# A change to a kernel

A Trainium2 kernel in raw Bass. Each change is traced through the code before it is run; then its result is given, and at the end why.

## The inputs

From the reference program:

~~~python
D_MODEL = 1024
BATCH = 1
SEQ = 128
DEPTH = 2
DEC_BATCH = 1
DEC_SEQ = 512
PAST_LEN = 128
GRID_W = 64
N_AB_LAYERS = (DEPTH + 1) // 2
N_CD_LAYERS = DEPTH // 2
MIX_WIDTH = D_MODEL
HEAD_DIM = 64
ROPE_THETA = 10000.0
RMS_EPS = 1e-6
Q_BLOCK = 128
CONV_W = 4
CONV_LEFT = 2
CONV_RIGHT = CONV_W - 1 - CONV_LEFT
LRU_WIDTH = MIX_WIDTH // 2
LRU_BLOCKS = 8
LRU_BW = LRU_WIDTH // LRU_BLOCKS
LRU_C = 8.0
DIFF_HEADS = (MIX_WIDTH // 2) // (2 * HEAD_DIM)
DIFF_QK = DIFF_HEADS * 2 * HEAD_DIM
DIFF_V = DIFF_HEADS * 2 * HEAD_DIM
IN_AB = 2 * LRU_WIDTH + 2 * DIFF_QK + DIFF_V
DELTA_HEADS = 4
DELTA_DK = (MIX_WIDTH // 2) // DELTA_HEADS
DELTA_DV = DELTA_DK
DELTA_WIDTH = DELTA_HEADS * DELTA_DV
DELTA_CONV_CH = 2 * DELTA_HEADS * DELTA_DK + DELTA_WIDTH
DELTA_CHUNK = 64
GQA_HEADS = (MIX_WIDTH // 2) // HEAD_DIM
GQA_KV_HEADS = 2
GQA_GROUP = GQA_HEADS // GQA_KV_HEADS
GQA_WIDTH = GQA_HEADS * HEAD_DIM
N_EXPERTS = 16
EC_CAPACITY_FACTOR = 2
EXPERT_FF = D_MODEL // 2
~~~

The reference program's inputs, by name, type and shape:

~~~text
x_prompt: float32 [1, 128, 1024]
x_sample: float32 [1, 512, 1024]
state_lru: float32 [1, 1, 2, 512]
cache_diff_k: float32 [1, 1, 128, 4, 2, 64]
cache_diff_v: float32 [1, 1, 128, 4, 128]
state_delta: float32 [1, 1, 2, 4, 128, 128]
cache_gqa_k: float32 [1, 1, 128, 2, 64]
cache_gqa_v: float32 [1, 1, 128, 2, 64]
c: float32 [1, 1024]
c_ctx: float32 [1024]
norm1_g: float32 [2, 1024]
norm2_g: float32 [2, 1024]
w_mod: float32 [2, 1024, 6144]
b_mod: float32 [2, 6144]
w_in_ab: float32 [1, 1024, 2560]
lru_conv_w: float32 [1, 4, 512]
lru_conv_b: float32 [1, 512]
lru_wa: float32 [1, 2, 8, 64, 64]
lru_ba: float32 [1, 2, 512]
lru_wi: float32 [1, 2, 8, 64, 64]
lru_bi: float32 [1, 2, 512]
lru_lam: float32 [1, 2, 512]
diff_q_gain: float32 [1, 64]
diff_k_gain: float32 [1, 64]
diff_lam: float32 [1, 4, 64]
diff_sub_gain: float32 [1, 128]
w_in_cd: float32 [1, 1024, 2832]
delta_conv_w: float32 [1, 4, 1536]
delta_a_log: float32 [1, 2, 4]
delta_dt_bias: float32 [1, 2, 4]
delta_norm_g: float32 [1, 128]
gqa_q_gain: float32 [1, 64]
gqa_k_gain: float32 [1, 64]
w_out: float32 [2, 1024, 1024]
router_w: float32 [2, 1024, 16]
exp_w1: float32 [2, 16, 1024, 512]
exp_w3: float32 [2, 16, 1024, 512]
exp_w2: float32 [2, 16, 512, 1024]
~~~

## The kernel

This version passes the check below. Parts that the changes do not touch are left out, as marked.

~~~python
from contextlib import ExitStack
import concourse.bass as bass
from concourse import mybir
F32 = mybir.dt.float32
U32 = mybir.dt.uint32
ACT = mybir.ActivationFunctionType
ALU = mybir.AluOpType
AX_X = mybir.AxisListType.X
P = 128
D = 1024
KD = D // P
NS, NP = 512, 128
# ... lines 13 to 20 left out
NE, CAPS, CAPP = 16, 64, 16
CAP = CAPS + CAPP
FF = 512
FT = FF // P
# ... lines 25 to 35 left out
    def add(self, name, pair=None):
# ... lines 37 to 49 left out
def build(nc, io, outs):
    with ExitStack() as ctx:
        def sb(name, shape, dt=F32):
            return ctx.enter_context(nc.sbuf_tensor(name, shape, dt))
        sems = {}
        def S(name):
            if name not in sems:
                sems[name] = ctx.enter_context(nc.semaphore("s_" + name))
            return sems[name]
        PSUM = ctx.enter_context(nc.psum_tensor("pairs", [P, 4, 1024], F32))
        pair_full = [S(f"pair_full{i}") for i in range(4)]
        pair_free = [S(f"pair_free{i}") for i in range(4)]
# ... lines 62 to 70 left out
        par = sb("par", [P, 784])
# ... lines 72 to 79 left out
        wr = sb("wr", [P, 2, KD, NE])
# ... lines 81 to 83 left out
        C = {n: cst[:, i, :] for i, n in enumerate(WHOLE)}
        C64 = {n: cst64[:, i, :] for i, n in enumerate(BLOCKS)}
# ... lines 86 to 97 left out
        hflat = hT[:, :, :].rearrange("p k t -> p (k t)")
# ... lines 99 to 101 left out
        dqg, dkg, gqg, gkg = (par[:, 64 * i:64 * i + 64] for i in range(4))
        dsg, dng = par[:, 256:384], par[:, 384:512]
        alog, dtb = par[:, 512:520], par[:, 520:528]
        dlam = par[:, 528:784]
# ... lines 106 to 122 left out
        def take(pe, name, pair=None):
            pair, n = units.add(name, pair)
            if n > 1:
                pe.wait_ge(pair_free[pair], n - 1)
            return PSUM[:, pair, :]
        def finish(ins, name):
            ins.then_inc(pair_full[units.of[name][0]], 1)
        def filled(eng, name):
            pair, n = units.of[name]
            eng.wait_ge(pair_full[pair], n)
            return PSUM[:, pair, :]
        def release(ins, name):
            ins.then_inc(pair_free[units.of[name][0]], 1)
        def emptied(eng, name):
            pair, n = units.of[name]
            eng.wait_ge(pair_free[pair], n)
# ... lines 139 to 143 left out
        ins = [[("in", l, c, 0) for c in order] for l, order in enumerate(((0, 1, 2, 3, 4), (4, 5, 0, 1, 2, 3)))]
# ... lines 145 to 152 left out
        for l in range(2):
            for i, c in enumerate(chunks[l]):
# ... lines 155 to 159 left out
            base = list(slot_uses)
            for s in range(6):
                slot_uses[s] += NE // 2
                slot_of["exp", l, s] = base[s]
# ... lines 164 to 188 left out
        moe_base = {}
        def setup_dma(act):
# ... lines 191 to 198 left out
            act.dma_start(par[:, :], io["params"].to_broadcast((P, 784))).then_inc(S("par_here"), 16)
# ... lines 200 to 213 left out
        def setup_gates_dma(act):
            q = S("late_here")
            for r in range(2):
                for i, w in enumerate(("lru_wa", "lru_wi")):
# ... lines 218 to 260 left out
        def setup_act(act, step):
# ... lines 262 to 264 left out
            act.activation(csil[:, :, 0:2].rearrange("p k g -> p g k"), c_cols.rearrange("p (g k) -> p g k", g=2),
                           ACT.Silu).then_inc(S("csil"), 1)
# ... lines 267 to 308 left out
        def mod_rows_pe(pe, i, pair=None):
# ... lines 310 to 322 left out
        def mod_turn_pe(pe, i, pair=None):
# ... lines 324 to 470 left out
        lb = [[hflat[:, 2560 + 0 * UW:2560 + UW], hflat[:, 2560 + UW:2560 + 2 * UW],
               hflat[:, 2560 + 2 * UW:2560 + 3 * UW], ar(7716, UW)],
# ... lines 473 to 540 left out
        def lru_dve(v, step):
            filled(v, ("pR", 0, 4, 2))
            v.wait_ge(S("u_ready"), 4)
            for i in range(9):
# ... lines 545 to 552 left out
                if i >= 1:
# ... lines 554 to 560 left out
                    r = slice(None, None, 1 if d == 0 else -1)
# ... lines 562 to 602 left out
        MOD_AT = {t: 8 + N_LRU_MODS + j for j, t in enumerate((1, 3, 5, 7, 9, 11, 13, 15, 16, 17))}
# ... lines 604 to 744 left out
        def diff_pe(pe):
# ... lines 746 to 749 left out
            for h in range(4):
                u = ("kT", h)
                ps = take(pe, u)
                c = slice(h * P, h * P + P)
# ... lines 754 to 797 left out
            for i, (t, h) in enumerate(ITS):
# ... lines 799 to 860 left out
        lg = ar(18700, NT, NE)
        affT = ar(18800, T)[0:NE, :]
        g16 = ar(19500, CAP)[0:NE, :]
        i16 = ar(19600, CAP)[0:NE, :].bitcast(U32)
        i16f = ar(19700, CAP)[0:NE, :]
        gateT = ar(19968, NE)[0:CAP, :]
        idxT = ar(19984, NE)[0:CAP, :].bitcast(U32)
# ... lines 868 to 871 left out
        def route_pe(pe, l):
            u = ("logit", l)
            ps = take(pe, u)
            for k in range(KD):
                pe.wait_ge(S("h_ready"), 16 * (2 * l + 1) + 2 * k + 2)
                pe.matmul(ps[0:NE, 0:NS], wr[:, l, k, :], hT[:, k, 0:NS], start=(k == 0), stop=(k == KD - 1))
                last = pe.matmul(ps[0:NE, NS:T], wr[:, l, k, :], hT[:, k, NS:T], start=(k == 0), stop=(k == KD - 1))
            finish(last, u)
            for t in range(NT):
# ... lines 881 to 885 left out
                if t == 0:
# ... lines 887 to 889 left out
                    for j in range(NT):
                        last = pe.transpose(ps[:, NE * j:NE * j + NE], affT[:, j * P:j * P + P], ident[0:NE, 0:NE])
# ... lines 892 to 895 left out
            for t in range(NT):
                last = pe.transpose(ps[0:NE, t * P:t * P + P], lg[:, t, :], ident)
            finish(last, u)
            def residual_rows(tiles):
                for t in tiles:
                    u = ("xr", t)
                    ps = take(pe, u)
                    for k in range(KD):
                        last = pe.transpose(ps[:, k * P:k * P + P], xT[:, k, t * P:t * P + P], ident)
                    finish(last, u)
            if l == 1:
                pe.wait_ge(S("x_half"), 24)
                for k in range(4, KD):
                    emptied(pe, ("out", 1, k))
                residual_rows((0, 1, 2))
            pe.wait_ge(S("top"), l + 1)
            u = ("gi", l)
            ps = take(pe, u)
            pe.transpose(ps[0:CAP, 0:16], g16, ident[0:NE, 0:NE])
            finish(pe.transpose(ps[0:CAP, 16:32], i16f, ident[0:NE, 0:NE]), u)
            if l == 1:
                residual_rows((3, 4))
        def beside_first_pe(pe, l):
            if l == 0:
                return
            for g in range(2):
                u = ("grow", g)
                ps = take(pe, u, 1 + g)
                for k in range(KD):
                    col = modt[:, 1, 40 + k, g:g + 1].broadcast_to((P, P))
                    last = pe.matmul(ps[:, k * P:k * P + P], col, ident, start=True, stop=True)
                finish(last, u)
        def beside_first_act(act, l):
            if l == 0:
                return
            for g in range(2):
                u = ("grow", g)
                release(copy(act, grow[:, g, :], filled(act, u)), u)
        def route_act(act, step, l):
            for t in range(NT):
                u = ("hr", l, t)
                release(copy(act, hrow[:, t, :], filled(act, u)), u)
                if t == 0:
                    act.wait_ge(S("lg_sub"), l + 1)
                    act.activation(lg, lg, ACT.Exp).then_inc(S("lg_exp"), 1)
            if l == 1:
                act.wait_ge(S("h_stored"), 32)
                for t in range(NT):
                    u = ("xr", t)
                    release(copy(act, xrow[:, t, :], filled(act, u)), u)
        def route_dve(v, step, l):
            u = ("logit", l)
            release(v.tensor_copy(affT, filled(v, u)[0:NE, 0:T]), u)
            u = ("lrow", l)
            ps = filled(v, u)[:, 0:80].rearrange("p (t e) -> p t e", e=NE)
            step(v.tensor_reduce(smx[:, 0:5], ps, AX_X, ALU.max))
            release(v.tensor_tensor(lg, ps, smx[:, 0:5].unsqueeze(2).broadcast_to((P, NT, NE)), ALU.subtract), u)
            emptied(v, u)
            mark(v).then_inc(S("lg_sub"), 1)
            v.wait_ge(S("lg_exp"), l + 1)
            step(v.tensor_reduce(smx[:, 5:10], lg, AX_X, ALU.add))
            step(v.reciprocal(smx[:, 5:10], smx[:, 5:10]))
            v.tensor_tensor(lg, lg, smx[:, 5:10].unsqueeze(2).broadcast_to((P, NT, NE)), ALU.mult)\
                .then_inc(S("aff"), 1)
            u = ("affT", l)
            release(v.tensor_copy(affT, filled(v, u)[0:NE, 0:T]), u)
            emptied(v, u)
            for (a, b), c0, rounds in ((seg[0], 0, CAPS // 8), (seg[1], CAPS, CAPP // 8)):
                for r in range(rounds):
                    c = slice(c0 + 8 * r, c0 + 8 * r + 8)
                    step(v.max(g16[:, c], affT[:, a:b]))
                    step(v.max_index(i16[:, c], g16[:, c], affT[:, a:b]))
                    step(v.match_replace(affT[:, a:b], g16[:, c], affT[:, a:b], -1.0))
            step(v.tensor_copy(i16f, i16))
            v.tensor_scalar(i16f[:, CAPS:CAP], i16f[:, CAPS:CAP], float(NS), None, ALU.add).then_inc(S("top"), 1)
            u = ("gi", l)
            ps = filled(v, u)
            step(v.tensor_copy(gateT, ps[0:CAP, 0:16]))
            release(v.tensor_copy(idxT, ps[0:CAP, 16:32]), u)
        def route_pool(g, l):
            for t in range(NT):
                emptied(g, ("hr", l, t))
            g.dma_start(DR["h", l].rearrange("(t p) d -> p t d", p=P), hrow).then_inc(S("h_stored"), 16)
        xe = [hflat[0:CAP, 1024 * i:1024 * i + 1024] for i in range(2)]
# ... lines 980 to 987 stand in the diff
                take(pe, u)
                units.uses[units.of[u][0]] -= 1
            base = list(units.uses)
            moe_base[l] = base
            def take_at(pair, i, n):
                pe.wait_ge(pair_free[pair], i * PER[pair] + (base[pair] + n))
            def gather_T(i, par):
                pe.wait_ge(S(f"gathered{par}"), (i - par) * 8 + (16 + 128 * l))
                take_at(0, i, 0)
                ps = PSUM[:, 0, :]
                for k in range(KD):
                    o = 512 * (k // 4) + CAP * (k % 4)
                    last = pe.transpose(ps[:, o:o + CAP], xe[par][:, k::KD], ident[0:CAP, 0:CAP])
                last.then_inc(pair_full[0], 1)
            def expert(i, par, nxt):
                s = 3 - 3 * par
# ... lines 1004 to 1032 stand in the diff
                                             w2[:, f, 512 * half:512 * half + 512], start=(f == 0), stop=(f == FT - 1))
                last.then_inc(pair_full[3], 1)
            gather_T(0, 0)
            beside_first_pe(pe, l)
            base[1:] = units.uses[1:]
            with pe.Fori(0, NE // 2 - 1) as i:
                expert(i * 2, 0, i * 2 + 1)
                expert(i * 2 + 1, 1, i * 2 + 2)
            expert(NE - 2, 0, NE - 1)
            expert(NE - 1, 1, None)
            for pair in range(4):
                units.uses[pair] = base[pair] + NE * PER[pair]
        def moe_act_run(act, l):
            base = moe_base[l]
            def xt(i, par):
                act.wait_ge(pair_full[0], i + (base[0] + 1))
# ... lines 1049 to 1059 stand in the diff
                act.wait_ge(S(f"y_room{par}"), (i - par) * 8 + (16 + 128 * l))
                act.activation(ye[par][:, 0:512], PSUM[0:CAP, 3, 0:512], ACT.Copy, scale=gateT[:, bass.ds(i, 1)])\
                    .then_inc(S("y_low"), 1)
            emptied(act, ("gi", l))
            xt(0, 0)
            beside_first_act(act, l)
            with act.Fori(0, NE // 2 - 1) as i:
                expert(i * 2, 0, i * 2 + 1)
                expert(i * 2 + 1, 1, i * 2 + 2)
            expert(NE - 2, 0, NE - 1)
            expert(NE - 1, 1, None)
# ... lines 1071 to 1081 stand in the diff
                                ALU.mult).then_inc(pair_free[3], 1)
            emptied(v, ("gi", l))
            with v.Fori(0, NE // 2) as i:
                expert(i * 2, 0)
                expert(i * 2 + 1, 1)
        def moe_pool(g, l):
            base = moe_base[l]
            emptied(g, ("gi", l))
            g.wait_ge(S("h_stored"), 16 * (l + 1))
            off = lambda e: bass.IndirectOffsetOnAxis(ap=idxT[:, e:e + 1], axis=0)
            def gather(e):
                if e >= 2:
                    g.wait_ge(pair_full[0], base[0] + e - 1)
                g.indirect_dma_start(xe[e % 2], None, DR["h", l], off(e)).then_inc(S(f"gathered{e % 2}"), 16)
            for e in range(3):
                gather(e)
            for e in range(NE):
                if e + 3 < NE:
                    gather(e + 3)
                g.wait_ge(pair_free[3], base[3] + e + 1)
                if e:
                    g.wait_ge(S(f"y_room{(e - 1) % 2}"), 16 * ((e - 1) // 2 + 1) + 16 + 128 * l)
                g.indirect_dma_start(DR["m", l], off(e), ye[e % 2], None, compute_op=ALU.add)\
                    .then_inc(S(f"y_room{e % 2}"), 16)
        def load_stream(sp):
            for c, s, prev in loads:
                if c[0] != "experts":
# ... lines 1109 to 1116 stand in the diff
                        sp.wait_ge(S("x_here"), 16 * NT)
                    if c == chunks[1][1]:
                        sp.wait_ge(S("m_quarter3"), 16)
                    src, n = chunk_src(c)
                    sp.dma_start(chunk(c), src.rearrange("(k p) n -> p k n", p=P)).then_inc(w_here[s], 16)
                    if c == ins[0][0]:
                        setup_late_dma(sp)
                        sp.wait_ge(S("zeroed"), 2)
                        setup_gates_dma(sp)
                    if c == wouts[c[1]][1]:
                        filled(sp, ("dyT", ST) if c[1] == 0 else ("cyT", 3))
                        sp.wait_ge(S("caches"), (48, 96)[c[1]])
                        for j in range(3):
                            load_expert(sp, c[1], 0, 0, j, False)
                else:
                    experts_stream(sp, c[1], prev)
        def load_expert(sp, l, i, par, j, wait):
# ... lines 1134 to 1140 stand in the diff
                dst, src = slots[s].rearrange("p (k n) -> p k n", n=D), w[:, bass.ds(i * FT, FT), :]
            else:
                dst, src = slots[s].unsqueeze(1), w[:, bass.ds(i, 1), :]
            sp.dma_start(dst, src).then_inc(w_here[s], 16)
        def experts_stream(sp, l, prev):
            load = lambda *a: load_expert(sp, l, *a)
            for j in sorted(range(3), key=lambda j: chunks[l].index(prev[j])):
                filled(sp, chunk_last[prev[j]])
                load(1, 1, j, False)
            with sp.Fori(1, NE // 2) as i:
                for par in range(2):
                    for j in range(3):
                        load(i * 2 + par, par, j, True)
        def gather_sum_act(act, l):
            for par in range(2):
                act.wait_ge(S(f"y_room{par}"), 16 + 128 + 128 * l)
            for pair in range(4):
                act.wait_ge(pair_free[pair], moe_base[l][pair] + NE * PER[pair])
            q = S("gqa_cache")
            act.dma_start(gk_c, io["cache_gqa_k"][0, 0].rearrange("t h d -> t (h d)")).then_inc(q, 16)
            act.dma_start(gv_c, io["cache_gqa_v"][0, 0].rearrange("t h d -> t (h d)")).then_inc(q, 16)
            for q in range(4):
                act.dma_start(rows_m[:, :, 256 * q:256 * q + 256],
                              DR["m", l][:, 256 * q:256 * q + 256].rearrange("(t p) d -> p t d", p=P))\
                    .then_inc(S(f"m_quarter{q}"), 16)
        def sum_pe(pe, l):
            un = ("nrm", 1, 0)
            acc = take(pe, un, 3)
            for k in range(KD + 3):
                if k < KD:
                    if k % 2 == 0:
                        pe.wait_ge(S(f"m_quarter{k // 2}"), 16)
                    u = ("ms", l, k)
                    ps = take(pe, u, k % 3)
                    for t in range(NT):
                        last = pe.transpose(ps[:, t * P:t * P + P], rows_m[:, t, k * P:k * P + P], ident)
                    finish(last, u)
                j = k - 3
                if j >= 0:
                    pe.wait_ge(S("sq"), 16 + j + 1)
                    for a, b in seg:
                        last = pe.matmul(acc[:, a:b], ones, sq_all[:, j, a:b], start=(j == 0), stop=(j == KD - 1))
            finish(last, un)
        mrow_out = xT[:, :, :].rearrange("p k t -> p (k t)").rearrange("p (t d) -> p t d", d=D)
        Y_TILES = {"dve": (0, 1, 4), "pool": (2, 3)}
        def y_load(act):
            for par in range(2):
                act.wait_ge(S(f"y_room{par}"), 16 + 128 + 128)
            for t in (0, 2, 1, 3, 4):
                act.dma_start(mrow_out[:, t, :], DR["m", 1][t * P:t * P + P, :]).then_inc(S(f"m_tile{t}"), 16)
        def y_rows(eng, step, tiles):
            for g in range(2):
                emptied(eng, ("grow", g))
            for t in tiles:
                eng.wait_ge(S(f"m_tile{t}"), 16)
                m = mrow_out[:, t, :]
                step(eng.tensor_tensor(m, m, grow[:, 0 if t < ST else 1, :], ALU.mult))
                eng.tensor_tensor(xrow[:, t, :], xrow[:, t, :], m, ALU.add).then_inc(S(f"y_tile{t}"), 1)
        def store_sp(sp, n_out):
            for t in (0, 2, 1, 3, 4):
                sp.wait_ge(S(f"y_tile{t}"), 1)
                dst = outs["y_sample"][0, t * P:t * P + P, :] if t < ST else outs["y_prompt"][0]
                sp.dma_start(dst, xrow[:, t, :]).then_inc(S("outputs"), 16)
            sp.wait_ge(S("outputs"), 16 * NT)
            sp.wait_ge(S("caches"), 16 * n_out)
        pad = ar(0, 12, PADW)
        gate = ar(7752, NT, 512)
        z2 = ar(10312, NT, 784)
        zq = z2[:, :, 16:528].rearrange("p t (h d) -> p t h d", d=HD)
        zk = z2[:, :, 528:656].rearrange("p t (h d) -> p t h d", d=HD)
        gqT = ar(14232, 4, T)
        gkT = ar(16792, 2, 768)
        gp = [ar(18328 + 1280 * i, 2, T) for i in range(2)]
        gaT = [ar(20888 + 1280 * i, 1280) for i in range(2)]
        upper = PSUM[:, 2:4, :].rearrange("p a b -> p (a b)")
        gturn, gres = upper[:, 0:1280], upper[:, 1536:1664]
        gscr = ar(18328, NT * 8, HD)
        kdup = ar(20888, NT, 256)
        cdup = ar(22168, 256)
        GP = [(t, m) for t in range(NT) for m in range(4)]
        TAPS = [(ct, tap) for ct in range(12) for tap in range(4)]
        cv = [hflat[:, UW * i:UW * i + UW] for i in range(3)]
# ... lines 1223 to 1298 left out
        def gqa_dve(v, step):
# ... lines 1300 to 1307 left out
            def maxes(j):
# ... lines 1309 to 1313 left out
                v.tensor_reduce(smx[:, 2 * (j % 4):2 * (j % 4) + 2], PSUM[:, 0:2, 0:n], AX_X, ALU.max, negate=True)\
# ... lines 1315 to 1345 left out
        def gqa_pe(pe):
# ... lines 1347 to 1403 left out
            pe.wait_ge(pair_free[3], units.uses[3])
# ... lines 1405 to 1421 left out
        KX = [heads(hflat[:, 1024 + 512 * d:1536 + 512 * d]) for d in range(2)]
        sdec = [heads(hflat[:, 512 * d:512 * d + 512]) for d in range(2)]
        dscr3 = hflat[:, 2048:2560]
# ... lines 1425 to 1438 left out
        neg_g = par[:, 528:568]
# ... lines 1440 to 1486 left out
        def delta_pe(pe):
# ... lines 1488 to 1520 left out
            def am(n):
                for d in range(2):
# ... lines 1523 to 1525 left out
                    for h in range(4):
                        for c in range(0, P, CK):
                            r = slice(c, c + CK)
# ... lines 1529 to 1534 left out
            for n in range(5):
                for s in range(1, 6):
                    for d in range(2):
# ... lines 1538 to 1544 left out
                        for h in range(4):
                            for c in range(0, P, CK):
                                r = slice(c, c + CK)
# ... lines 1548 to 1558 left out
                    for d in range(2):
# ... lines 1560 to 1562 left out
                        for h in range(4):
                            for c in range(0, P, CK):
                                r = slice(c, c + CK)
# ... lines 1566 to 1582 left out
                for ci in range(2):
                    r = [slice(64 * chunk_at(ci, d), 64 * chunk_at(ci, d) + 64) for d in range(2)]
# ... lines 1585 to 1641 left out
        def delta_act(act, step):
            def silu(ct):
                act.wait_ge(S("cv_tap"), 4 * ct + 4)
                act.activation(pad[:, ct, 0:UW], pad[:, ct, 0:UW], ACT.Silu).then_inc(S("cv_silu"), 1)
            for ct in range(8):
                silu(ct)
# ... lines 1648 to 1650 left out
            for ct in range(8, 12):
                silu(ct)
# ... lines 1653 to 1669 left out
            act.activation(gate, gate, ACT.Silu).then_inc(S("gate_silu"), 1)
# ... lines 1671 to 1726 left out
        def delta_dve(v, step):
            for ct in range(8):
                conv_read(v, ct)
            for j, x in enumerate((qsq, ksq)):
# ... lines 1731 to 1739 left out
            def unit_rows(tiles):
                for t in tiles:
                    for j, x in enumerate((dq, dk)):
# ... lines 1743 to 1774 left out
            for n in range(5):
                for s in range(1, 6):
                    for d in range(2):
# ... lines 1778 to 1781 left out
                        else:
                            ps = heads64(ps[:, 256:512])
                            top, low = slice(0, CK), slice(CK, P)
# ... lines 1785 to 1803 left out
                for ci in range(2):
                    for d in range(2):
                        c = chunk_at(ci, d)
                        r = slice(64 * c, 64 * c + 64)
# ... lines 1808 to 1814 left out
                    for d in range(2):
                        c = chunk_at(ci, d)
                        r = slice(64 * c, 64 * c + 64)
# ... lines 1818 to 2054 left out
        def _(sp):
            load_stream(sp)
            store_sp(sp, 6)
# ... lines 2058 to 2097 left out
~~~

## The check

Each version is built for the chip and then run in the instruction-level simulator with its race detector on. The run must end, and the outputs must be finite and agree with the reference within bounds. A version can fail by a data race, a semaphore race, a deadlock, NaN or inf, wrong values, a read of memory that it has not written, or a refusal by the build. The simulator fills memory that was never written with NaN and refuses most reads of bytes that still belong to an earlier tile.

## Change 1, to the kernel above

~~~diff
--- before.py
+++ after.py
@@ -980,8 +980,11 @@
         ye = [hflat[0:CAP, 2048 + 1024 * i:3072 + 1024 * i] for i in range(2)]
         xeT = [ar(20000 + 640 * i, 2, 4 * CAP) for i in range(2)]
         hid = [ar(21280 + 320 * i, FT, CAP) for i in range(2)]
-        slu = [hflat[:, 4096 + 80 * i:4176 + 80 * i] for i in range(2)]
-        PER = (1, 2, 2, 1)
+        slu = [hflat[:, 4096 + 320 * i:4416 + 320 * i].rearrange("p (f t) -> p f t", f=FT) for i in range(2)]
+        PER = (1, 1, 2, 1)
+        lin = [PSUM[:, 1, 0:FT * CAP].rearrange("p (f t) -> p f t", f=FT),
+               PSUM[:, 2, :].rearrange("p (h b) -> p h b", h=2)[:, :, 0:2 * CAP].rearrange("p h (f t) -> p h f t", f=2)]
+        lin_of = lambda j, f: lin[1][:, f // 2, f % 2, :] if j else lin[0][:, f, :]
         def moe_pe(pe, l):
             while units.next % 4:
                 u = ("skip", l, units.next)
@@ -1004,29 +1007,23 @@
                 w1, w3 = (slots[s + j].rearrange("p (k n) -> p k n", n=FF) for j in range(2))
                 w2 = slots[s + 2].rearrange("p (k n) -> p k n", n=D)
                 pe.wait_ge(pair_free[0], i + (base[0] + 1))
-                for j in range(2):
+                for j, w in enumerate((w1, w3)):
                     pe.wait_ge(w_here[s + j], (i - par) * 8 + 16 * (slot_of["exp", l, s + j] + 1))
-                for f in range(FT):
-                    pair = 1 + f % 2
-                    take_at(pair, i, f // 2)
-                    ps = PSUM[:, pair, :]
-                    for w, o in ((w1, 0), (w3, 512)):
+                    take_at(1 + j, i, 0)
+                    for f in range(FT):
                         for k in range(KD):
                             rhs = xeT[par][:, k // 4, CAP * (k % 4):CAP * (k % 4) + CAP]
                             for c in range(0, P, 64):
-                                last = pe.matmul(ps[c:c + 64, o:o + CAP], w[:, k, f * P + c:f * P + c + 64], rhs,
+                                last = pe.matmul(lin_of(j, f)[c:c + 64, :], w[:, k, f * P + c:f * P + c + 64], rhs,
                                                  start=(k == 0), stop=(k == KD - 1))
-                    last.then_inc(pair_full[pair], 1)
+                        if f == FT - 1 or (j, f) == (1, 1):
+                            last.then_inc(pair_full[1 + j], 1)
                 if nxt is not None:
                     gather_T(nxt, 1 - par)
                 pe.wait_ge(w_here[s + 2], (i - par) * 8 + 16 * (slot_of["exp", l, s + 2] + 1))
                 take_at(3, i, 0)
-                for f0, f1 in ((0, FT - 1), (FT - 1, FT)):
-                    if f0 == 0:
-                        pe.wait_ge(pair_free[1], i * 2 + (base[1] + 2))
-                        pe.wait_ge(pair_free[2], i * 2 + (base[2] + 1))
-                    else:
-                        pe.wait_ge(pair_free[2], i * 2 + (base[2] + 2))
+                for f0, f1 in ((0, 2), (2, FT)):
+                    pe.wait_ge(pair_free[2], i * 2 + (base[2] + f1 // 2))
                     for half in range(2):
                         for f in range(f0, f1):
                             last = pe.matmul(PSUM[0:CAP, 3, 512 * half:512 * half + 512], hid[par][:, f, :],
@@ -1049,11 +1046,8 @@
                 ps = PSUM[:, 0, :].rearrange("p (a b) -> p a b", a=2)[:, :, 0:4 * CAP]
                 act.activation(xeT[par], ps, ACT.Copy).then_inc(pair_free[0], 1)
             def expert(i, par, nxt):
-                for f in range(FT):
-                    pair = 1 + f % 2
-                    act.wait_ge(pair_full[pair], i * 2 + (base[pair] + f // 2 + 1))
-                    act.wait_ge(pair_free[pair], i * 2 + (base[pair] + f // 2))
-                    act.activation(slu[f % 2], PSUM[:, pair, 0:CAP], ACT.Silu).then_inc(S("silu"), 1)
+                act.wait_ge(pair_full[1], i + (base[1] + 1))
+                act.activation(slu[par], lin[0], ACT.Silu).then_inc(pair_free[1], 1)
                 if nxt is not None:
                     xt(nxt, 1 - par)
                 act.wait_ge(pair_full[3], i + (base[3] + 1))
@@ -1071,11 +1065,12 @@
         def moe_dve(v, l):
             base = moe_base[l]
             def expert(i, par):
-                for f in range(FT):
-                    pair = 1 + f % 2
-                    v.wait_ge(S("silu"), i * 4 + (64 * l + f + 1))
-                    v.tensor_tensor(hid[par][:, f, :], slu[f % 2], PSUM[:, pair, 512:512 + CAP], ALU.mult)\
-                        .then_inc(pair_free[pair], 1)
+                v.wait_ge(pair_free[1], i + (base[1] + 1))
+                for h in range(2):
+                    f = slice(2 * h, 2 * h + 2)
+                    v.wait_ge(pair_full[2], i * 2 + (base[2] + h + 1))
+                    v.tensor_tensor(hid[par][:, f, :], slu[par][:, f, :], lin[1][:, h], ALU.mult)\
+                        .then_inc(pair_free[2], 1)
                 v.wait_ge(pair_full[3], i + (base[3] + 1))
                 v.wait_ge(S("y_low"), i + (16 * l + 1))
                 v.tensor_scalar(ye[par][:, 512:1024], PSUM[0:CAP, 3, 512:1024], gateT[:, bass.ds(i, 1)], None,
@@ -1109,8 +1104,7 @@
                     if prev is not None:
                         if prev[0] == "experts":
                             l = prev[1]
-                            pair, n = (2, 2 * NE) if s < 2 else (3, NE)
-                            sp.wait_ge(pair_full[pair], moe_base[l][pair] + n)
+                            sp.wait_ge(pair_full[1 + s], moe_base[l][1 + s] + NE * PER[1 + s])
                         else:
                             filled(sp, chunk_last[prev])
                     if c == chunks[0][1]:
@@ -1134,7 +1128,7 @@
             base = moe_base[l]
             s = 3 - 3 * par + j
             if wait:
-                pair = 3 if j == 2 else 2
+                pair = 1 + j
                 sp.wait_ge(pair_full[pair], i * PER[pair] + (base[pair] - PER[pair]))
             w = (W1, W3, W2)[j][l]
             if j == 2:
~~~

### Trace

1. Hunks in order.
   - Hunk 1: `slu` grows from 80 to 320 columns per parity, in `hflat[:, 4096:4736]`. `PER` becomes (1, 1, 2, 1). `lin[0]` is pair 1, columns 0:320. `lin[1]` is pair 2, columns 0:160 and 512:672.
   - Hunk 2 (PE): pair 1 holds all w1 products and pair 2 all w3 products. There is one `pair_full[1]` and two `pair_full[2]` increments per expert, and the w2 waits change.
   - Hunk 3 (ACT): one Silu per expert, incrementing `pair_free[1]`. The semaphore `silu` and a WAR wait go.
   - Hunk 4 (DVE): two multiplies, each incrementing `pair_free[2]`.
   - Hunks 5 and 6 (SP): slot reuse waits name pair `1 + s` or `1 + j`.

2. Shapes. FT*CAP = 4*80 = 320 fp32, or 1280 bytes, inside one 2 KiB bank. In `lin[1]`, "(h b)" with h=2 gives two 512-column banks. The slice 0:160 splits into f=2, t=80. `lin_of(1, 3)` is `lin[1][:, 1, 1, :]`, columns 592:672. `[c:c+64, :]` leaves 64 by 80, matching 64 weight columns and an 80-column rhs. The DVE operands are all [128, 2, 80], with only one input in PSUM. The output `hid` and `slu` are SBUF fp32, both starting at partition 0. Everything is legal.

3. Do four accumulation groups in one bank destroy each other? The Trainium skill's PSUM page says `first_mm` clears written bits over the bank and the written quadrants, leaving data intact. For j=0, f=0 runs k=0..7 to its end before f=1 issues its start. Inside one k, c=0 covers quadrants 0-1 and c=64 covers quadrants 2-3, so neither clears the other. f=0's finished sums are only stored data by the time f=1 clears bits. The same holds for f=0,1 and f=2,3 of pair 2. No sum is resumed after a foreign clear.

4. Increment counts. The condition is `f == FT - 1 or (j, f) == (1, 1)`: at j=0 only f=3 fires, so pair 1 gets 1. At j=1, f=1 and f=3 fire, so pair 2 gets 2. This matches `PER`. The increments sit on matmuls, which complete in program order by the TensorE page. With b1 = base[1] and b2 = base[2]:
   - Expert 0 brings `pair_full[1]` to b1+1 and `pair_full[2]` to b2+1, then b2+2.
   - Expert 7 brings them to b1+8 and b2+15, b2+16.
   - Expert 15 brings them to b1+16 and b2+31, b2+32.
   
   ACT waits for `i + (base[1] + 1)`: b1+1, b1+8, b1+16. DVE waits for `i * 2 + (base[2] + h + 1)`: b2+1 and b2+2 at first, b2+31 and b2+32 at last. All exact.

5. Do the bases agree at l=1, where `grow` also uses pairs 1 and 2? `take(pe, u, 1 + g)` adds one use to each, then `base[1:] = units.uses[1:]` mutates the list held in `moe_base`. ACT releases both before its first Silu, through `beside_first_act`. DVE's wait `pair_free[1] >= i + base[1] + 1` therefore cannot be met by a `grow` release, because that release only reaches base[1]. Skip units take and then subtract one use, with neither finish nor release. The count holds.

6. PE refill of PSUM. `take_at(1, i, 0)` waits for `pair_free[1] >= i + b1`. At i=1 that is b1+1, the Silu of expert 0 completed. `take_at(2, i, 0)` waits for 2i+b2: at i=1, both DVE multiplies of expert 0; at i=15, b2+30. Does DVE reading pair 2 collide with PE still writing pair 2? At h=0 DVE reads columns 0:160 in the first bank while PE writes f=2,3 at 512:672 in the second. The first bank is rewritten only after both releases. ACT reads pair 1 while PE is on pair 2. No bank is shared at one time.

7. The removed ACT wait on `pair_free` protected `slu`. Can Silu i overwrite `slu[par]` while DVE still reads it for expert i-2? Before reaching expert i, ACT passed `pair_full[3] >= (i-2) + base[3] + 1`. That increment comes from the final w2 matmul of i-2, behind PE's wait `pair_free[2] >= (i-2)*2 + base[2] + 2`. That value is the second DVE multiply's completion. For i=2: DVE h=1 of expert 0, PE w2, ACT `pair_full[3]`, Silu 2. The full chain consists of waits, so the WAR is ordered.

8. `slu` RAW: DVE waits for `pair_free[1]`, incremented by the very activation that writes all 320 columns. This replaces `silu`. `hid` RAW: w2 with (0, 2) waits for b2+2i+1 and reads f=0,1; with (2, 4) it waits for b2+2i+2 and reads f=2,3. Since `f1 // 2` is 1 then 2, these are right. `hid[par]` WAR: DVE at i-2 waited for `pair_full[3]` of i-2, after all w2 reads. The w2 accumulation is split across halves, but half 0 and half 1 are different banks, with `start` only at f=0.

9. `hflat` space. Its width is KD*T = 8*640 = 5120 and the new end is 4736, so it is in bounds. `xe` ends at 2048 and `ye` at 4096. Old `hT` values in columns 4256:4736 are read by PE for the logits and `hr` transposes, all issued before expert 0; ACT's first Silu waits for a later matmul's increment. Later reuse starts after `gather_sum_act` waits for every `pair_free`; for pair 2 that is moe_base+32, covering the last `slu` read. Definitions of `grow`, `hrow` and `xrow` are left out; nothing printed puts them in 4256:4736, and `grow`, holding two 1024-column rows, cannot fit in the 864 columns after the old `slu`.

10. Deadlock around an expert. PE j=0 of i needs Silu i-1, which needs only `pair_full[1]` of i-1. ACT then does xt(nxt), whose transposes PE issues after w1 and w3 of i. PE's j=1 needs DVE i-1, which needs Silu i-1, `pair_full[2]` of i-1 and, from its preceding expert, `pair_full[3]` and `y_low` of i-2. Each points backward. `xeT[1 - par]` is rewritten after `pair_full[0]` from transposes issued behind expert i-1's matmuls. No cycle forms.

11. Weight streaming. j=0 waits for `pair_full[1] >= i + b1 - 1`; i=2 gives b1+1, expert 0's w1 all read. j=1 waits for 2i+b2-2; i=2 gives b2+2, expert 0's w3 all read. j=2 uses pair 3 at i+base[3]-1. At i=15 the values are b1+14, b2+28, base[3]+14, all expert 13's.

12. After the experts, `pair_full[1 + s]` would index past 3 for s of 3 or more. Does such a load occur? Slot assignment is left out. `experts_stream` takes `prev[j]` for `range(3)` and loads expert 1 into slots 0..2 after those chunks, while expert 0 goes to slots 3..5 with no slot wait, only behind `dyT` or `cyT` and `caches`. The old test `s < 2` else pair 3 likewise fits w1, w3, w2 in slots 0, 1, 2. That points to chunks cycling through three slots. For s=0,1,2 the thresholds are +16, +32, +16, covering expert 15's reads.

13. Remaining uses of `PER`: `units.uses[pair] = base[pair] + NE * PER[pair]` and the waits in `gather_sum_act` give 16 for pair 1, the number ACT releases. `sum_pe` then takes pairs from matching counts. The removed `silu` semaphore has no printed waiter left.

14. The riskiest new access is Silu's write of `slu[par]` without a direct wait on DVE; `act.wait_ge(pair_full[3], i + (base[3] + 1))`, together with PE's wait on `pair_free[2]`, closes it. The residual doubt is the unseen slot numbering in step 12 and unseen tenants of `hflat`. The forecast is a pass.

Verdict before the run: it passes the check (chance of passing: 90 in 100).

### Result

The version passed the check. It also gave the right result on a Trainium2 chip.

## Why change 1 passed

A near version failed with a data race:

~~~text
PsumBankConflict: PSUM bank conflict (core 0): DVE READ(pairs) and the earlier PE WRITE(pairs) both use PSUM bank 4, partitions 0-31, and nothing orders them: the earlier instruction is PE instruction #1229 and engine DVE is only synchronized with PE instructions through #1218.
Prior Instruction I-1655 :  PE Matmult out=[dt.float32@pairs_set+2208:[[4096, 64], [1, 80]]] in=[dt.float32@arena_set+20400:[[23480, 128], [1, 80]], dt.float32@arena_set+6912:[[23480, 128], [1, 64]]] start_tensor_calc=False stop_tensor_calc=False tile_size=(128, 64) tile_position=(0, 0) 
[cut]
~~~

From that version to this one:

~~~diff
--- before.py
+++ after.py
@@ -983,5 +983,7 @@
         slu = [hflat[:, 4096 + 320 * i:4416 + 320 * i].rearrange("p (f t) -> p f t", f=FT) for i in range(2)]
         PER = (1, 1, 2, 1)
-        gated = [PSUM[:, 1 + j, 0:FT * CAP].rearrange("p (f t) -> p f t", f=FT) for j in range(2)]
+        lin = [PSUM[:, 1, 0:FT * CAP].rearrange("p (f t) -> p f t", f=FT),
+               PSUM[:, 2, :].rearrange("p (h b) -> p h b", h=2)[:, :, 0:2 * CAP].rearrange("p h (f t) -> p h f t", f=2)]
+        lin_of = lambda j, f: lin[1][:, f // 2, f % 2, :] if j else lin[0][:, f, :]
         def moe_pe(pe, l):
             while units.next % 4:
@@ -1013,5 +1015,5 @@
                             rhs = xeT[par][:, k // 4, CAP * (k % 4):CAP * (k % 4) + CAP]
                             for c in range(0, P, 64):
-                                last = pe.matmul(gated[j][c:c + 64, f, :], w[:, k, f * P + c:f * P + c + 64], rhs,
+                                last = pe.matmul(lin_of(j, f)[c:c + 64, :], w[:, k, f * P + c:f * P + c + 64], rhs,
                                                  start=(k == 0), stop=(k == KD - 1))
                         if f == FT - 1 or (j, f) == (1, 1):
@@ -1046,5 +1048,5 @@
             def expert(i, par, nxt):
                 act.wait_ge(pair_full[1], i + (base[1] + 1))
-                act.activation(slu[par], gated[0], ACT.Silu).then_inc(pair_free[1], 1)
+                act.activation(slu[par], lin[0], ACT.Silu).then_inc(pair_free[1], 1)
                 if nxt is not None:
                     xt(nxt, 1 - par)
@@ -1068,5 +1070,5 @@
                     f = slice(2 * h, 2 * h + 2)
                     v.wait_ge(pair_full[2], i * 2 + (base[2] + h + 1))
-                    v.tensor_tensor(hid[par][:, f, :], slu[par][:, f, :], gated[1][:, f, :], ALU.mult)\
+                    v.tensor_tensor(hid[par][:, f, :], slu[par][:, f, :], lin[1][:, h], ALU.mult)\
                         .then_inc(pair_free[2], 1)
                 v.wait_ge(pair_full[3], i + (base[3] + 1))
~~~

The most exposed point is the early hand-over inside pair 2. PE increments `pair_full[2]` at `(j, f) == (1, 1)` and goes on with f=2. On `pair_full[2]` DVE's h=0 multiply waits only for `i * 2 + (base[2] + h + 1)`, so it may read while PE still writes.

The `lin[1]` layout keeps this legal. f=0,1 sit in columns 0:160 of the pair's first bank, and f=2,3 in 512:672, its second bank.

The near version packed all four f into columns 0:320 through `gated`. Its message names a PE write at pairs+2208. Pair 2 starts at 2048, so this is column 160, which is f=2. With 512 fp32 per bank it lies in bank 4, the bank of the DVE read. DVE was synchronized with PE only through #1218, and the write was #1229. The read's columns are not printed; it is likely the h=0 multiply of f=0,1.

The deciding rule is the Trainium skill's PSUM page: guard PSUM by bank × quadrant, not by address, because disjoint columns of one bank still collide. The message applies the same rule.

The removed ACT wait is covered too. Silu i follows `pair_full[3]` of i-2, and PE reaches that increment only after both DVE releases of i-2.

The trace in hindsight. The forecast was right. Step 6 decided it: it asked whether DVE's read meets PE's later writes, and placed them at 0:160 and 512:672 in separate banks. Step 7 closed the lost ACT wait through PE's wait on `pair_free[2]`. Step 10 is too narrow where it says that Silu i-1 "needs only `pair_full[1]` of i-1": ACT runs in order, so that Silu also stands behind ACT's waits of expert i-2, on `pair_full[3]` and `y_room`. Those point backward too, so its conclusion holds.

Step 12 rested on left-out slot numbering when it said "chunks cycling through three slots". Step 9 rested partly on definitions left out for `grow`, `hrow` and `xrow`. The simulator pass settles both doubts for the check. The reported right result on a Trainium2 chip supports the version there, though a right result alone does not prove those orderings.

To carry over. When one PSUM pair is handed over in parts while TensorE keeps filling it, map each part's columns to its 2 KiB bank, since disjoint columns do not make an early read safe. Where a WAR wait is removed, follow the remaining waits from the old reader to the new writer.
